# Gated-delta-rule phase: 32x32 block inversion split over all 32 lanes, block products and column sums as 32-wide PE tiles, query norms from squared queries, fill schedule retuned

A Trainium2 kernel in Tile, reviewed for correctness before it was run.

## The reference

~~~python
import jax, jax.numpy as jnp
from jax import lax
import numpy as np
D_MODEL = 1024
BATCH = 1
SEQ = 1024
DEPTH = 1
CHUNK = 64
N_MEM = 256
GDN_HEAD_DIM = 128
GDN_WIDTH = D_MODEL
GDN_HEADS = GDN_WIDTH // GDN_HEAD_DIM
CONV_WIDTH = 4
GLA_HEADS = 4
GLA_KEY_WIDTH = D_MODEL // 2
GLA_VAL_WIDTH = D_MODEL
GLA_KEY_DIM = GLA_KEY_WIDTH // GLA_HEADS
GLA_VAL_DIM = GLA_VAL_WIDTH // GLA_HEADS
GLA_GATE_RANK = 16
GLA_GATE_TAU = 16.0
XATTN_HEADS = 4
XATTN_HEAD_DIM = D_MODEL // XATTN_HEADS
D_FF = 4 * D_MODEL
NORM_EPS = 1e-6
IN_SIZES = (GDN_WIDTH, GDN_WIDTH, GDN_WIDTH, GDN_WIDTH, GDN_HEADS, GDN_HEADS,
            GLA_KEY_WIDTH, GLA_KEY_WIDTH, GLA_VAL_WIDTH, GLA_VAL_WIDTH, GLA_GATE_RANK,
            D_MODEL, D_MODEL)
IN_WIDTH = 4 * GDN_WIDTH + 2 * GDN_HEADS + 2 * GLA_KEY_WIDTH + 2 * GLA_VAL_WIDTH + GLA_GATE_RANK + 2 * D_MODEL
kernel_name = "hybrid_gdn_gla_gated_merge_xattn_sqrelu"
def rmsnorm(x, g):
    xf = x.astype(jnp.float32)
    y = xf * lax.rsqrt(jnp.mean(xf * xf, axis=-1, keepdims=True) + NORM_EPS)
    return (y * g.astype(jnp.float32)).astype(x.dtype)
def l2norm(x):
    return x * lax.rsqrt(jnp.sum(x * x, axis=-1, keepdims=True) + NORM_EPS)
def causal_depthwise_conv(x, w):
    c = x.shape[-1]
    return lax.conv_general_dilated(
        x, w.astype(x.dtype)[:, None, :], window_strides=(1,),
        padding=[(w.shape[0] - 1, 0)], dimension_numbers=("NWC", "WIO", "NWC"),
        feature_group_count=c)
def to_chunks(t, n_heads):
    b, s, _ = t.shape
    return t.reshape(b, s // CHUNK, CHUNK, n_heads, -1).transpose(0, 3, 1, 2, 4)
def scalar_chunks(t):
    b, s, h = t.shape
    return t.reshape(b, s // CHUNK, CHUNK, h).transpose(0, 3, 1, 2)
def from_chunks(t):
    b, h, n, c, d = t.shape
    return t.transpose(0, 2, 3, 1, 4).reshape(b, n * c, h, d)
def gated_delta_rule_chunked(q, k, v, g, beta):
    dk, dv = k.shape[-1], v.shape[-1]
    idx = jnp.arange(CHUNK)
    strict = idx[:, None] > idx[None, :]
    incl = idx[:, None] >= idx[None, :]
    gc = jnp.cumsum(g, axis=-1)
    decay = jnp.exp(jnp.where(incl, gc[..., :, None] - gc[..., None, :], -jnp.inf))
    kk = jnp.einsum('bhnid,bhnjd->bhnij', k, k)
    lower = jnp.where(strict, beta[..., :, None] * kk * decay, 0.0)
    rhs = jnp.concatenate([beta[..., None] * v, (beta * jnp.exp(gc))[..., None] * k], axis=-1)
    sol = lax.linalg.triangular_solve(lower, rhs, left_side=True, lower=True, unit_diagonal=True)
    u, w = sol[..., :dv], sol[..., dv:]
    a_qk = jnp.einsum('bhnid,bhnjd->bhnij', q, k) * decay
    q_dec = q * jnp.exp(gc)[..., None]
    k_dec = k * jnp.exp(gc[..., -1:] - gc)[..., None]
    g_end = jnp.exp(gc[..., -1])
    xs = tuple(jnp.moveaxis(t, 2, 0) for t in (u, w, q_dec, a_qk, k_dec, g_end))
    def step(state, inp):
        u_c, w_c, q_c, a_c, k_c, ge = inp
        delta = u_c - jnp.einsum('bhcd,bhde->bhce', w_c, state)
        o = jnp.einsum('bhcd,bhde->bhce', q_c, state) + jnp.einsum('bhij,bhje->bhie', a_c, delta)
        state = ge[..., None, None] * state + jnp.einsum('bhcd,bhce->bhde', k_c, delta)
        return state, o
    s0 = jnp.zeros(q.shape[:2] + (dk, dv), q.dtype)
    _, o = lax.scan(step, s0, xs)
    return jnp.moveaxis(o, 0, 2)
def gla_chunked(q, k, v, gk):
    dk, dv = k.shape[-1], v.shape[-1]
    idx = jnp.arange(CHUNK)
    incl = idx[:, None] >= idx[None, :]
    bc = jnp.cumsum(gk, axis=-2)
    b_ref = bc[..., CHUNK // 2:CHUNK // 2 + 1, :]
    a_qk = jnp.einsum('bhnid,bhnjd->bhnij', q * jnp.exp(bc - b_ref), k * jnp.exp(b_ref - bc))
    o_intra = jnp.einsum('bhnij,bhnje->bhnie', jnp.where(incl, a_qk, 0.0), v)
    q_dec = q * jnp.exp(bc)
    k_dec = k * jnp.exp(bc[..., -1:, :] - bc)
    g_end = jnp.exp(bc[..., -1, :])
    xs = tuple(jnp.moveaxis(t, 2, 0) for t in (q_dec, o_intra, k_dec, v, g_end))
    def step(state, inp):
        q_c, oi_c, k_c, v_c, ge = inp
        o = jnp.einsum('bhcd,bhde->bhce', q_c, state) + oi_c
        state = ge[..., :, None] * state + jnp.einsum('bhcd,bhce->bhde', k_c, v_c)
        return state, o
    s0 = jnp.zeros(q.shape[:2] + (dk, dv), q.dtype)
    _, o = lax.scan(step, s0, xs)
    return jnp.moveaxis(o, 0, 2)
def setup_inputs(seed: int = 0) -> dict:
    key = jax.random.key(seed)
    ks = iter(jax.random.split(key, 32))
    nrm = lambda shape, scale: jax.random.normal(next(ks), shape, jnp.float32) * scale
    gain = lambda n: 1.0 + nrm((DEPTH, n), 0.02)
    a_log = jnp.log(jax.random.uniform(next(ks), (DEPTH, GDN_HEADS), jnp.float32, 1.0, 16.0))
    dt = jnp.exp(jax.random.uniform(next(ks), (DEPTH, GDN_HEADS), jnp.float32, np.log(1e-3), np.log(1e-1)))
    dt_bias = dt + jnp.log(-jnp.expm1(-dt))
    return {
        "x": nrm((BATCH, SEQ, D_MODEL), 1.0),
        "mem": nrm((BATCH, N_MEM, D_MODEL), 1.0),
        "norm_mix_g": gain(D_MODEL),
        "w_in": nrm((DEPTH, D_MODEL, IN_WIDTH), D_MODEL ** -0.5),
        "gdn_conv_w": nrm((DEPTH, CONV_WIDTH, 3 * GDN_WIDTH), CONV_WIDTH ** -0.5),
        "gdn_a_log": a_log,
        "gdn_dt_bias": dt_bias,
        "gdn_norm_g": gain(GDN_HEAD_DIM),
        "gla_w_gate2": nrm((DEPTH, GLA_GATE_RANK, GLA_KEY_WIDTH), GLA_GATE_RANK ** -0.5),
        "gla_b_gate": nrm((DEPTH, GLA_KEY_WIDTH), 0.1),
        "gla_norm_g": gain(GLA_VAL_DIM),
        "w_branch_gdn": nrm((DEPTH, GDN_WIDTH, D_MODEL), GDN_WIDTH ** -0.5),
        "w_branch_gla": nrm((DEPTH, GLA_VAL_WIDTH, D_MODEL), GLA_VAL_WIDTH ** -0.5),
        "w_out": nrm((DEPTH, D_MODEL, D_MODEL), D_MODEL ** -0.5),
        "norm_xattn_g": gain(D_MODEL),
        "norm_mem_g": gain(D_MODEL),
        "xattn_wq": nrm((DEPTH, D_MODEL, D_MODEL), D_MODEL ** -0.5),
        "xattn_wk": nrm((DEPTH, D_MODEL, D_MODEL), D_MODEL ** -0.5),
        "xattn_wv": nrm((DEPTH, D_MODEL, D_MODEL), D_MODEL ** -0.5),
        "xattn_wo": nrm((DEPTH, D_MODEL, D_MODEL), D_MODEL ** -0.5),
        "norm_mlp_g": gain(D_MODEL),
        "mlp_w1": nrm((DEPTH, D_MODEL, D_FF), D_MODEL ** -0.5),
        "mlp_w2": nrm((DEPTH, D_FF, D_MODEL), D_FF ** -0.5),
        "norm_final_g": 1.0 + nrm((D_MODEL,), 0.02),
    }
def reference(x, mem, norm_mix_g, w_in, gdn_conv_w, gdn_a_log, gdn_dt_bias, gdn_norm_g,
              gla_w_gate2, gla_b_gate, gla_norm_g, w_branch_gdn, w_branch_gla, w_out,
              norm_xattn_g, norm_mem_g, xattn_wq, xattn_wk, xattn_wv, xattn_wo,
              norm_mlp_g, mlp_w1, mlp_w2, norm_final_g):
    dt = x.dtype
    f32 = jnp.float32
    bsz, seq, _ = x.shape
    split_at = [int(v) for v in np.cumsum(IN_SIZES)[:-1]]
    for i in range(DEPTH):
        h = rmsnorm(x, norm_mix_g[i])
        proj = h @ w_in[i].astype(dt)
        (gq, gk_, gv, gz, ga, gb, lq, lk, lv, lr, lgate, gate_a, gate_b) = jnp.split(proj, split_at, axis=-1)
        qkv = jax.nn.silu(causal_depthwise_conv(jnp.concatenate([gq, gk_, gv], -1), gdn_conv_w[i]))
        cq, ck, cv = jnp.split(qkv.astype(f32), [GDN_WIDTH, 2 * GDN_WIDTH], axis=-1)
        q_a = l2norm(to_chunks(cq, GDN_HEADS)) * (GDN_HEAD_DIM ** -0.5)
        k_a = l2norm(to_chunks(ck, GDN_HEADS))
        v_a = to_chunks(cv, GDN_HEADS)
        g_a = -jnp.exp(gdn_a_log[i].astype(f32)) * jax.nn.softplus(ga.astype(f32) + gdn_dt_bias[i].astype(f32))
        beta_a = jax.nn.sigmoid(gb.astype(f32))
        o_a = gated_delta_rule_chunked(q_a, k_a, v_a, scalar_chunks(g_a), scalar_chunks(beta_a))
        o_a = rmsnorm(from_chunks(o_a).astype(dt), gdn_norm_g[i]) * jax.nn.silu(gz.reshape(bsz, seq, GDN_HEADS, GDN_HEAD_DIM))
        y_a = o_a.reshape(bsz, seq, GDN_WIDTH) @ w_branch_gdn[i].astype(dt)
        log_fg = jax.nn.log_sigmoid((lgate @ gla_w_gate2[i].astype(dt)).astype(f32) + gla_b_gate[i].astype(f32)) / GLA_GATE_TAU
        q_b = to_chunks(lq.astype(f32), GLA_HEADS) * (GLA_KEY_DIM ** -0.5)
        k_b = to_chunks(lk.astype(f32), GLA_HEADS)
        v_b = to_chunks(lv.astype(f32), GLA_HEADS)
        o_b = gla_chunked(q_b, k_b, v_b, to_chunks(log_fg, GLA_HEADS))
        o_b = rmsnorm(from_chunks(o_b).astype(dt), gla_norm_g[i]) * jax.nn.silu(lr.reshape(bsz, seq, GLA_HEADS, GLA_VAL_DIM))
        y_b = o_b.reshape(bsz, seq, GLA_VAL_WIDTH) @ w_branch_gla[i].astype(dt)
        merged = jax.nn.sigmoid(gate_a) * y_a + jax.nn.sigmoid(gate_b) * y_b
        x = x + merged @ w_out[i].astype(dt)
        h = rmsnorm(x, norm_xattn_g[i])
        m = rmsnorm(mem.astype(dt), norm_mem_g[i])
        q = (h @ xattn_wq[i].astype(dt)).reshape(bsz, seq, XATTN_HEADS, XATTN_HEAD_DIM)
        k = (m @ xattn_wk[i].astype(dt)).reshape(bsz, -1, XATTN_HEADS, XATTN_HEAD_DIM)
        v = (m @ xattn_wv[i].astype(dt)).reshape(bsz, -1, XATTN_HEADS, XATTN_HEAD_DIM)
        s = jnp.einsum('bshd,bmhd->bhsm', q, k).astype(f32) * (XATTN_HEAD_DIM ** -0.5)
        p = jax.nn.softmax(s, axis=-1).astype(dt)
        o = jnp.einsum('bhsm,bmhd->bshd', p, v).reshape(bsz, seq, D_MODEL)
        x = x + o @ xattn_wo[i].astype(dt)
        h = rmsnorm(x, norm_mlp_g[i])
        x = x + jnp.square(jax.nn.relu(h @ mlp_w1[i].astype(dt))) @ mlp_w2[i].astype(dt)
    return rmsnorm(x, norm_final_g)
_drawn_inputs = setup_inputs
def setup_inputs(seed=0):
    import zlib
    import numpy as np
    out = dict(_drawn_inputs(seed))
    spreads = {}
    factors = {'norm_mix_g': 3.325,
     'gdn_norm_g': 8.0,
     'gla_b_gate': 3.995,
     'gla_norm_g': 8.0,
     'norm_xattn_g': 8.0,
     'norm_mem_g': 8.0,
     'norm_mlp_g': 14.066,
     'norm_final_g': 8.426}
    for name, (base, spread) in spreads.items():
        noise = np.random.default_rng([zlib.crc32(name.encode()), seed]).standard_normal(out[name].shape)
        drawn = base * np.exp(spread * noise) if base else spread * noise
        out[name] = __import__('jax').numpy.asarray(drawn.astype(out[name].dtype))
    for name, factor in factors.items():
        out[name] = (out[name] * factor).astype(out[name].dtype)
    return out
~~~

## The kernel before

This version passed the check below.

Parts that the change does not touch are left out, as marked.

~~~python
import heapq
from collections import defaultdict, deque
from contextlib import ExitStack
import numpy as np
import concourse.bass as bass
import concourse.tile as tile
from concourse import mybir
from concourse.masks import make_identity
F32 = mybir.dt.float32
F32R = mybir.dt.float32r
AF = mybir.ActivationFunctionType
ALU = mybir.AluOpType
AX = mybir.AxisListType
MUL, ADD, SUB = ALU.mult, ALU.add, ALU.subtract
P = 128
D = 1024
T = 1024
NB = 8
MEM = 256
GH = 8
LH = 4
XH = 4
EPS = 1e-6
HALF = 512
NEG = -1.0e30
NFILL = 4
GF = (8, 32, 18, 24, 24, 16, 8)
RAWS = 4
DK = 15
WLO = 3
LA, FLU = 3, 78
RING = 4
SC0, SC1, V0 = 38, 28, 400
SQ = ((27, 0, 28, 9), (25, 8, 24, 0), (19, 30), (9, 17))
DIRP, FW = (6,), 5
DXB = 6
EXB, THB, GLOV, TE = 5, 1, (0, 2, 4, 6), 1
FA, FB, FC, FD, FE, FG, FH, FI = 23, 31, 30, 20, 47, 24, 1, 0
SE = ((0, 0, 0, 0, 0, 0, 0, 0), (0, 1, 0, 1, 1, 1, 0, 1), (0, 1, 0, 1, 0, 1, 0, 0))
FJ = 12
KRAW = 4
LAYW = (("raw", 2048, 3), ("whi", 4096, 2), ("wlo", 4096, 2))
FF = ((24, 24), (24, 24))
HEAD = (0, 1, 2)
EV = (('K2', 1, 'x0'), ('K3', 1, 'kk'), ('V0', 4, 'x1'), ('V1', 1, 's0'), ('V1', 12, 'n0'), ('V2', 12, 's1'), ('V3', 1, 'kv'), ('V3', 4, 'n1'))
LOVU = (5,)
LOV = (0, 2, 5)
def c3(t):
    return t.rearrange("p (c t) -> p c t", t=P)
def bcol(t, n):
    return t.rearrange("p (c t) -> p c t", t=1).broadcast_to([P, t.shape[1], n])
OPCODES = ("Matmult", "Activation", "TensorTensor", "TensorScalarPtr", "DMACopy", "Memset", "TensorCopy", "TensorReduce",
           "Reciprocal", "StreamTranspose", "TensorScalarAffineSelect")
ENGINES = {mybir.EngineType.PE: "tensor", mybir.EngineType.DVE: "vector", mybir.EngineType.Activation: "scalar",
           mybir.EngineType.Pool: "gpsimd", mybir.EngineType.SP: "sync"}
EXTRA = (('k', 'v', 't', 'q'), ('v', 't', 'k', 'q'), ('v', 't', 'k', 'q'), ('v', 't', 'k', 'q'))
QB, FOLDB = 2, 2
SFILL, PFILL, TFILL = 3, (3, 15), (2, 26, 4, 4, 6, 10)
FILL = ((7,), ('z0', 6, 10, 'z6'), (9, 'z3', 'z1', 'z5'), ('z2', 'z4', 'O1', 'O0', 11, 8, 14, 'O3'), ('O2', 'z7', 13, 12))
LASTG = (15, 5)
LAYP = (('PF', 8192, 1), ('k1', 4096, 2), ('NT1', 4096, 2), ('NT0', 4096, 2), ('Pm', 4096, 1), ('dm', 4096, 2), ('k0', 4096, 2), ('kdt0', 4096, 2), ('kdt1', 4096, 2), ('pr', 1024, 1), ('q', 4096, 2))
LAYQ = (('AT', 4096, 2), ('v0', 4096, 2), ('acc', 2048, 2), ('sz', 2048, 2), ('v1', 4096, 2), ('X', 4096, 2))
OUT = "out_0_dram"
HOLD, MARGIN = 0, 0
SOON = 0
ROUNDS, TOP, PAD, WINDOW, LOAD, HORIZON, LAND, RATE = 1, 228656, 128, 3413, 1283, 30000, 2600, 300
ISSUE = 400
HEADIN = ('in_memT_dram', 'in_wk_dram', 'in_wv_dram')
def size(ap):
    n = 1
    for _, w in ap.ap[1:]:
        n *= w
    return n
class Op:
    dma = port = False
    early = 0
    table = 0
    bytes = 0
    def __init__(self, ins, flex):
        eng = self.eng = ENGINES[ins.engine]
        ins_, outs = [[x for x in q if getattr(x, "bass_ap", None) is not None] for q in (ins.ins, ins.outs)]
        n = size(outs[0])
        psum = lambda x: x.bass_ap.tensor.name[:3] in ("pd_", "ps_")
        self.name, self.opcode, self.acc = ins.name, ins.opcode, []
        for w, q in enumerate((ins_, outs)):
            for x in q:
                p = x.ap[0][0]
# ... lines 88 to 95 left out
        sums = ins.opcode == "TensorTensor"
        two = sum(size(x) > 1 and not psum(x) for x in ins_) > 1
        self.flex = flex and sums and two and n > 16
        scalar = n > 1 and any(size(x) == 1 for x in ins_)
        far = [x for x in ins_ + outs if not psum(x) and x.ap[-1][0] * 4 > 64]
        scan = 118 * (getattr(ins, "is_tensor_tensor_scan", None) or False)
        times = {"vector": (150 + scan + n * 1.042 + 60 * scalar, 85, 34, 35), "gpsimd": (290 + n * 1.98 if sums else 160 + n * 0.9, 45, 60, 35)}
        if sums and n <= 16:
            times["gpsimd"] = 430 + n * 152, 45, 60, 35
        if ins.opcode == "TensorReduce":
            times["vector"] = 150 + size(ins_[0]) * 1.042, 85, 34, 35
        if ins.opcode == "StreamTranspose":
            times["vector"] = 1880 if far else 1245, 85, 34, 35
        if ins.opcode == "Memset" and far:
            times["gpsimd"] = 450, 45, 60, 35
        self.times = {e: (d - early, early + own, early + lat) for e, (d, early, own, lat) in times.items()}
        if ins.opcode == "DMACopy":
            self.dma, self.cost, self.own, self.lat = True, ISSUE, LAND, LAND
            self.bytes = n * 4 * outs[0].ap[0][1]
            if ins_[0].bass_ap.tensor.name in HEADIN:
                self.bytes *= RATE / 390
        elif eng == "tensor":
            m = size(ins_[0])
            if ins.is_transpose:
                self.cost = m * 0.85
            elif ins_[0].dtype == F32R:
                self.cost = m * 0.4463 + (4 if m < HALF else 0)
            elif max(m, size(ins_[1])) == 64 or size(ins_[1]) == 32:
                self.cost = 80 if size(ins_[1]) == 64 else 20 + m / 4
            else:
                self.cost = max(m, size(ins_[1])) * 1.667 + 8
            self.own, self.lat = 0, 203
        elif eng == "scalar":
            d = (150 if psum(ins_[0]) else 190) + n * 0.84 + 90 * scalar + n * 0.9 * bool(far)
            broken = any(len(x.ap) > 2 and any(st != x.ap[-1][0] * x.ap[-1][1] for st, _ in x.ap[-2:-1]) for x in ins_ + outs)
            self.cost, self.own, self.lat = d - 100 + 240 * (len(outs) > 1) + 140 * broken, 130, 135
            self.table = {AF.Ln: 1, AF.Exp: 2, AF.Tanh: 6, AF.Silu: 4}.get(ins.func, 0)
        else:
            self.port = eng == "gpsimd" or (n > 16 or two) and not any(psum(x) for x in ins_ + outs)
            self.take(eng)
    def take(self, eng):
        self.eng = eng
        self.cost, self.own, self.lat = self.times[eng]
    def to(self, other, raw):
        if other.eng == self.eng and not self.dma:
            return self.own if raw else 0
        return self.lat + {"tensor": 20, "gpsimd": 45}.get(other.eng, 0)
class Mark:
    eng, port, dma, flex, acc, cost, lat, opcode, bytes, table = "mark", False, False, False, (), 0, 0, "", 0, 0
    def to(self, other, raw):
        return 0
    def __init__(self, pool, at):
        self.pool, self.at = pool, at
class Plan:
    def __init__(self, tc):
        self.tc, self.marks, self.calls, self.early, self.tied = tc, [], [], [], []
        self.ops, self.pools, self.tiles, self.top = [], {}, {}, {"left": [], "right": [], "psum": []}
    def trace(self):
        return self.tc.nc.cur_bb.bb.instructions
    def pool(self, pool, side, bufs):
        below = self.top[side] = [p for p in self.top[side] if p["open"]]
        self.pools[id(pool)] = q = {"side": side, "below": list(below), "tags": {}, "open": True, "bufs": bufs, "pool": pool,
                                    "marks": [m for m in self.marks if (m.pool["side"] == "psum") == (side == "psum")]}
        below.append(q)
        return q
    def close(self, q):
        q["open"] = False
        self.marks.append(Mark(q, len(self.trace())))
    def extent(self, q):
        w = lambda p: sum(n * k for n, k in p["tags"].values())
        base, n = sum(w(b) for b in q["below"]), w(q)
        return (TOP - base - n, TOP - base) if q["side"] == "right" else (base, base + n)
    def tile(self, pool, tag, bufs, name, nbytes):
        q = self.pools[id(pool)]
        n, k = q["tags"].get(tag, (0, 0))
        q["tags"][tag] = max(n, nbytes), max(k, bufs or q["bufs"])
        self.tiles[name] = q, tag, nbytes
    def place(self, name):
        q, tag, nbytes = self.tiles[name]
        lo = self.extent(q)[0]
        for t, (n, k) in q["tags"].items():
            if t == tag:
                return lo, lo + n * k
            lo += n * k
    def depend(self):
        ops = self.ops
        at = {id(o): i for i, o in enumerate(ops)}
        ends, room = {}, {}
        of = {id(q): k for k, q in self.pools.items()}
        for k, q in self.pools.items():
            a, b = self.extent(q)
            over = [m for m in q["marks"] if self.extent(m.pool)[0] < b + PAD and a < self.extent(m.pool)[1] + PAD]
            ends[k] = [at[id(m)] for m in over]
            room[k] = [of[id(m.pool)] for m in over]
        end = {}
        for i, o in enumerate(ops):
# ... lines 192 to 257 left out
        return deps
    def latest(self, deps, at, end):
        ops, n = self.ops, len(self.ops)
        last = [end] * n
# ... lines 262 to 278 left out
    def forward(self, deps, prio):
# ... lines 280 to 303 left out
        def done(us, e, i):
            for u in us:
                ready[u] = max(ready[u], e + (0 if i is None else ops[i].to(ops[u], i in self.raw[u])))
                left[u] -= 1
                if not left[u]:
                    arrive(u)
        def run(i, t):
            o = ops[i]
            if o.port:
# ... lines 313 to 331 left out
        def held(p, i, now):
            return ops[i].cost > HOLD and any(r <= now + HOLD and prio[j] < p - MARGIN for w in ("vector", "flex") for r, j in wait_q[w])
        def take(e, now):
            q, f = now_q[e], now_q["flex"]
# ... lines 336 to 412 left out
    def apply(self, made):
        ins = [i for i in self.trace() if i.engine in ENGINES and i.opcode in OPCODES]
        assert [i.opcode for i in ins] == made[2]
        for q in made[0]:
            for i, j in zip(q, q[1:]):
                self.tc.add_manual_dep(ins[j], ins[i].name, mybir.DependencyInfo(
                    mybir.DependencyClass.NoSync, mybir.DependencyReason.DATA))
class Either:
    def __init__(self, nc, plan, made, name):
        self.nc, self.plan, self.made, self.name = nc, plan, made, name
    def __getattr__(self, op):
# ... lines 424 to 429 left out
class Chip:
    def __init__(self, nc, plan, made):
        self.sync, self.scalar, self.tensor = nc.sync, nc.scalar, nc.tensor
        self.vector, self.gpsimd = (Either(nc, plan, made, e) for e in ("vector", "gpsimd"))
class Planned(Exception):
    pass
class Layer:
# ... lines 437 to 444 left out
    def pool(self, ctx, name, side, bufs=1):
        p = ctx.enter_context(self.tc.tile_pool(name=name, bufs=bufs, side=side, reuse_waits="tile"))
# ... lines 447 to 450 left out
    def made_in(self, pool, shape, dt, tag, name, bufs):
        kw = {} if bufs is None else {"bufs": bufs}
        t = pool.tile(list(shape), dt, tag=tag, name=name, **kw)
        self.plan.tile(pool, tag, bufs, (t if isinstance(t, bass.AP) else t[:]).tensor.name, 4 * int(np.prod(shape[1:])))
        return t
    def room(self, pool, nbytes):
        self.til(pool, [P, nbytes // 4], "room", bufs=1)
    def lay(self, pool, tags):
        for tag, nbytes, bufs in tags:
            self.til(pool, [P, nbytes // 4], tag, bufs=bufs)
    def psd(self):
        return self.made_in(self.ps, [P, HALF], F32, "d", self.name("pd"), 4)
    def pss(self):
        return self.made_in(self.ps, [P, HALF], F32, "s", self.name("ps"), 4)
    def load(self, dst, src):
# ... lines 466 to 515 left out
    def rsqrt(self, pool, v, n):
        nc = self.nc
        y = self.til(pool, [P, max(n, 8)], "rs_y", bufs=2)[:, :n]
        t = self.til(pool, [P, max(n, 8)], "rs_t", bufs=2)[:, :n]
        o = self.til(pool, [P, max(n, 8)], "rs_o", bufs=3)[:, :n]
        nc.gpsimd.tensor_tensor(y, v, self.mhalf[:, :n], ALU.pow)
        nc.vector.tensor_tensor(t, y, y, MUL)
# ... lines 523 to 526 left out
    def split(self, raw, hi, lo, lo_eng=None):
        nc = self.nc
        nc.scalar.activation(hi, raw, AF.Copy)
        (lo_eng or nc.gpsimd).tensor_tensor(lo, raw, hi.bitcast(F32), SUB)
    def wunit(self, wp, src, lo_eng=None):
        hi = self.til(wp, [P, NB, P], "whi", F32R, bufs=2)
        lo = self.til(wp, [P, NB, P], "wlo", F32R, bufs=2)
        for i in range(2):
            s = slice(4 * i, 4 * i + 4)
            raw = self.til(wp, [P, 4, P], "raw", bufs=3)
            self.load(raw, src[:, s])
            self.split(raw, hi[:, s], lo[:, s], lo_eng)
        return hi, lo
    def wpart(self, src, shape, lo_eng=None, lp=None, before=None, rp=None):
# ... lines 541 to 543 left out
            self.til(self.wp, [P] + shape, "wop", F32R, bufs=RING)
        n = 2 if before else 1
        for i in range(n):
            if before:
                before(i)
            s = (slice(None), slice(i * shape[0] // n, (i + 1) * shape[0] // n))
            self.load(raw[s], src[s])
            self.split(raw[s], hi[s], lo[s], lo_eng)
        return hi, lo
    def transpose4(self, srcs):
        pt = self.pss()
        for i, s in enumerate(srcs):
            self.nc.tensor.transpose(pt[:, i * P:(i + 1) * P], s, self.ident)
        return pt
    def slot(self, name, shape=(NB, HALF), dt=F32R):
        pool = self.bp if name[0] == "A" else self.bp2
        return self.til(pool, (P,) + shape, name, dt, bufs=1)
    def colsum(self, out, src, n):
        for i in range(n):
            self.nc.tensor.matmul(out[:, i:i + 1], src[:, i * P:(i + 1) * P], self.ones, start=True, stop=True)
    def rms_cols(self, pool, acc, n, scale=1.0 / D):
        pt = self.pss()
        self.colsum(pt, acc, n)
        v = self.til(pool, [P, 16], "n_v", bufs=2)[:, :n]
        self.nc.vector.tensor_scalar(v, pt[:, :n], scale, EPS, MUL, ADD)
        return self.rsqrt(pool, v, n)
    def rows_of(self, r, n):
        pt = self.pss()
        for i in range(n):
            self.nc.tensor.matmul(pt[:, i * P:(i + 1) * P], r[:, i:i + 1].broadcast_to([P, P]), self.ident,
                                  start=True, stop=True)
        return pt
    def sumsq_add(self, pool, acc, blk, src, eng, tag, bufs):
        nc = self.nc
        if blk == 0:
            nc.scalar.activation(acc, src, AF.Square)
            return
        q = self.til(pool, [P, HALF], tag, bufs=bufs)[:, :src.shape[1]]
        nc.scalar.activation(q, src, AF.Square)
        eng.tensor_tensor(acc, acc, q, ADD)
    def scaled_split(self, pool, src, g, rb, hi, lo, lo_eng, tag, bufs):
        q = self.til(pool, [P, HALF], tag, bufs=bufs)
        self.nc.vector.scalar_tensor_tensor(q, src, g, rb, MUL, MUL)
        self.split(q, hi, lo, lo_eng)
    def consts(self):
        nc, a = self.nc, self.a
        cp = self.cp = self.pool(self.ctx, "const", "left")
        self.room(cp, 160)
        self.ident = self.til(cp, [P, P], "ident")
        make_identity(self.tc.nc, self.ident)
        self.mhalf = self.til(cp, [P, 16], "mhalf")
        nc.vector.memset(self.mhalf, -0.5)
        self.ones = self.til(cp, [P, 1], "ones")
        nc.vector.memset(self.ones, 1.0)
        cols = self.til(cp, [P, 56], "cols")
        nc.scalar.dma_start(cols, a["cols"])
        self.g_mix, self.g_x = cols[:, 0:8], cols[:, 8:16]
        self.g_mem, self.g_mlp = cols[:, 16:24], cols[:, 24:32]
        self.b_gate, self.g_fin = cols[:, 32:36], cols[:, 48:56]
        self.a_log, self.dt_bias = cols[:, 39:40], cols[:, 40:41]
        self.g_gdn, self.g_gla = cols[:, 36:37], cols[:, 37:39]
        self.convw = self.til(cp, [P, 24, 4], "convw")
        nc.sync.dma_start(self.convw, a["convw"])
        self.tm = self.til(cp, [P, NB, 2, GH], "tm")
        self.geg = self.til(cp, [P, NB, GH], "geg")
        self.gneg = self.til(cp, [P, NB, GH], "gneg")
    def phase0(self, xp):
        nc, a = self.nc, self.a
        with ExitStack() as ctx:
            sp = self.pool(ctx, "p0", "right")
            mraw = self.til(sp, [P, NB, MEM], "mraw", bufs=1)
            mT = self.til(sp, [P, 2, NB, MEM], "mT", F32R, bufs=1)
            def mem_piece(i):
                self.load(mraw[:, 2 * i:2 * i + 2], a["memT"][:, 2 * i:2 * i + 2])
                for k in (2 * i, 2 * i + 1):
                    g = self.g_mem[:, k:k + 1]
                    nc.scalar.activation(mT[:, 0, k], mraw[:, k], AF.Copy, scale=g)
                    nc.vector.scalar_tensor_tensor(mT[:, 1, k], mraw[:, k], g, mT[:, 0, k].bitcast(F32), MUL, SUB)
            xs = self.xs = []
            def load_x(half, ks):
                if len(xs) == half:
                    xs.append(self.til(xp, [P, NB, HALF], "x", bufs=2))
                for k in ks:
                    k = slice(2 * k, 2 * k + 2)
                    self.load(xs[half][:, k], a["xT"][:, k, half * HALF:(half + 1) * HALF])
            def sums(src, w):
# ... lines 630 to 634 left out
            def project(which, u):
# ... lines 636 to 641 left out
                yield
                pts = [self.psd() for _ in range(2)]
                for i in range(2):
                    for j in range(2):
                        js = slice(j * P, (j + 1) * P)
                        yield from self.mm3(pts[j][:, :MEM], [((w[i][0][:, k, js], w[i][1][:, k, js]),
                                                               (mT[:, 0, 4 * i + k], mT[:, 1, 4 * i + k]))
                                                              for k in range(4)], i == 0, i == 1)
                for j in range(2):
                    nc.scalar.activation(dst[:, u * 2 + j], pts[j][:, :MEM], AF.Copy)
            def keep(which):
                t = kv[which]
                for i in range(2):
                    x = t[:, 4 * i:4 * i + 4]
                    nc.vector.tensor_tensor(x, x, rm[1].rearrange("p (a b) -> p a b", a=1).broadcast_to([P, 4, MEM]), MUL)
                    nc.sync.dma_start(self.kvd[which][:, 4 * i:4 * i + 4], x)
            def x_norm(half, acc, n):
# ... lines 659 to 772 left out
    BANK = (0, 1, 0, 2, 0, 2, 0)
# ... lines 774 to 953 left out
    def gla_scan(self, sp, AT, kdt, qdec, v, ge, nfill):
        nc = self.nc
        ss = self.til(sp, [P, NB], "ss", bufs=2)
        S = None
        for c in range(NB):
# ... lines 959 to 965 left out
            if c < NB - 1:
# ... lines 967 to 971 left out
                S = S2
# ... lines 973 to 976 left out
        return ss
    def gla_norm(self, sp, v, ss):
        nc = self.nc
        vv = self.til(sp, [P, NB], "vv", bufs=2)
# ... lines 981 to 1106 left out
    def gdn_cols(self, sq):
# ... lines 1108 to 1110 left out
        pt = self.pss()
        nc.tensor.matmul(pt[:, :NB * GH], self.ident[:, P - 1:P].broadcast_to([P, P]), self.tm[:, :, 0], start=True, stop=True)
        last = pt[:, :NB * GH].rearrange("p (c h) -> p c h", h=GH)
        nc.vector.tensor_tensor(k, last, self.tm[:, :, 0], SUB)
        nc.scalar.activation(k, k, AF.Exp)
        nc.scalar.activation(g, last, AF.Exp)
    def gdn_decay(self, sp, h, st):
        nc = self.nc
        dm = st["dm"] = self.til(sp, [P, NB, P], "dm", bufs=2)
        nc.sync.dma_start(dm.rearrange("p a b -> p (a b)"), self.gcd[h:h + 1, :].broadcast_to([P, T]))
        nc.gpsimd.affine_select(dm, dm, pattern=[[0, NB], [1, P]], compare_op=ALU.is_ge, fill=NEG,
                                base=0, channel_multiplier=-1)
        nc.vector.tensor_tensor(dm, dm, self.tm[:, :, 0, h:h + 1].broadcast_to([P, NB, P]), SUB)
        nc.scalar.activation(dm, dm, AF.Exp)
    def sumsq(self, sp, pt, ss):
        for i in range(4):
            jk = self.til(sp, [P, P], "jk", bufs=1)
            self.nc.scalar.activation(jk, pt[:, i * P:(i + 1) * P], AF.Square, accum_out=ss[:, i:i + 1])
    def gdn_keys(self, sp, sq, heads):
        nc = self.nc
        ss = self.til(sq, [P, 2, NB], "ssk", bufs=2)
        for e, (h, st) in enumerate(heads):
            kd = st["kd"] = self.til(sp, [P, NB, P], f"kdt{h // 2 % 2}", bufs=2)
            for g in range(2):
                gs = slice(4 * g, 4 * g + 4)
                pt = self.transpose4([st["k"][:, 4 * g + i, :] for i in range(4)])
                self.sumsq(sq, pt, ss[:, e, gs])
                nc.vector.tensor_tensor(kd[:, gs, :], c3(pt), self.kf[:, gs, h:h + 1].broadcast_to([P, 4, P]), MUL)
                yield
        v, b, nb, vs = (self.til(sq, [P, 2, NB], t, bufs=2) for t in ("vv", "b", "nb", "vs"))
        flat = lambda t: t.rearrange("p a b -> p (a b)")
        nc.vector.tensor_scalar(flat(v), flat(ss), 1.0, EPS, MUL, ADD)
        r = self.rsqrt(sq, flat(v), 2 * NB)
        h = heads[0][0]
# ... lines 1145 to 1150 left out
    def gdn_gram(self, sp, heads):
        nc = self.nc
        for h, st in heads:
            k, dm, nb = st["k"], st["dm"], st["nb"]
            NT = st["NT"] = self.til(sp, [P, NB, P], f"NT{h // 2 % 2}", bufs=2)
            for g in range(2):
                pt = self.pss()
                for i in range(4):
                    kc = k[:, 4 * g + i, :]
                    nc.tensor.matmul(pt[:, i * P:(i + 1) * P], kc, kc, start=True, stop=True)
                for i in range(4):
                    c = 4 * g + i
                    nc.vector.scalar_tensor_tensor(NT[:, c, :], pt[:, i * P:(i + 1) * P], nb[:, c:c + 1], dm[:, c, :],
                                                   MUL, MUL)
                yield
    def gdn_queries(self, sq, heads):
        nc = self.nc
        for e, (h, st) in enumerate(heads):
            k, q, dm = st["k"], st["q"], st["dm"]
            AT = st["AT"] = self.til(sq, [P, NB, P], "AT", bufs=2)
            for g in range(2):
                gs = slice(4 * g, 4 * g + 4)
                pt = self.pss()
                for i in range(4):
                    nc.tensor.matmul(pt[:, i * P:(i + 1) * P], k[:, 4 * g + i, :], q[:, 4 * g + i, :],
                                     start=True, stop=True)
                nc.vector.tensor_tensor(AT[:, gs, :], c3(pt), dm[:, gs, :], MUL)
                yield
    def gdn_qnorm(self, sq, heads):
        nc = self.nc
        ss = self.til(sq, [P, 2, NB], "ssq", bufs=2)
        for e, (h, st) in enumerate(heads):
            for g in range(2):
                pt = self.transpose4([st["q"][:, 4 * g + i, :] for i in range(4)])
                self.sumsq(sq, pt, ss[:, e, 4 * g:4 * g + 4])
                yield
        eq = heads[0][1]["eq"] = self.til(sq, [P, 2, NB], "eq", bufs=2)
        nc.vector.tensor_scalar(eq.rearrange("p a b -> p (a b)"), ss.rearrange("p a b -> p (a b)"),
                                P * EPS, EPS * P * EPS, MUL, ADD)
    def gdn_subst(self, sp, sq, sts):
        nc = self.nc
        C = self.til(sq, [P, 32, 32], "X", bufs=2)
        nc.gpsimd.memset(C[:, :, 16:32], 0.0)
        for e, st in enumerate(sts):
            for b in range(4):
                q = slice(32 * b, 32 * b + 32)
                nc.scalar.activation(C[q, :, 8 * e:8 * e + 8],
                                     st["NT"][q, :, 32 * b:32 * b + 32].rearrange("p u i -> p i u"), AF.Copy)
            for b in range(4):
                q = slice(32 * b, 32 * b + 32)
                nc.gpsimd.memset(st["NT"][q, :, 32 * b:32 * b + 32], 0.0)
        X = self.til(sq, [P, 32, 32], "X", bufs=2)
        nc.vector.transpose(X, C)
        Pm = self.til(sp, [P, 32, 32], "Pm", bufs=1)
        nc.gpsimd.memset(Pm, 0.0)
        nc.gpsimd.memset(Pm.rearrange("p a b -> p (a b)")[:, 0:1024:33], 1.0)
        for c in range(31):
            m, n = 31 - c, c + 1
            pr = self.til(sp, [P, 256], "pr", bufs=1)[:, :m * n].rearrange("p (m n) -> p m n", n=n)
            nc.vector.tensor_tensor(pr, X[:, c + 1:32, c:c + 1].broadcast_to([P, m, n]),
                                    Pm[:, c:c + 1, 0:n].broadcast_to([P, m, n]), MUL)
            nc.vector.tensor_tensor(Pm[:, c + 1:32, 0:n], Pm[:, c + 1:32, 0:n], pr, ADD)
        t1 = self.til(sq, [P, 32, 32], "X", bufs=2)
        nc.vector.transpose(t1, Pm)
        t2 = self.til(sq, [P, 32, 32], "X", bufs=2)
        nc.vector.transpose(t2, Pm.rearrange("p i j -> p j i"))
        PF = self.til(sp, [P, 16, P], "PF", bufs=1)
        nc.gpsimd.memset(PF, 0.0)
        for b in range(4):
            q = slice(32 * b, 32 * b + 32)
            nc.scalar.activation(PF[q, :, q].rearrange("p u i -> p i u"), t2[q, :, 0:16], AF.Copy)
        return PF, t1
    def gdn_inverse(self, sts, PF, t1):
        nc = self.nc
        groups = [(st["NT"], 4 * g, 8 * e + 4 * g) for e, st in enumerate(sts) for g in range(2)]
        for NT, u, v in groups:
            pt = self.pss()
            for i in range(4):
                nc.tensor.matmul(pt[:, i * 96:(i + 1) * 96], NT[:, u + i, :], PF[:, v + i, 0:96], start=True, stop=True)
            nc.scalar.activation(PF[:, v:v + 4, 0:96], pt[:, :384].rearrange("p (a b) -> p a b", a=4), AF.Copy)
        yield
        for e, st in enumerate(sts):
            for b in (3, 2, 1, 0):
                q = slice(32 * b, 32 * b + 32)
                nc.vector.tensor_copy(st["NT"][q, :, q].rearrange("p u i -> p i u"), t1[q, :, 8 * e:8 * e + 8])
        for b in (2, 1, 0):
            q, s = slice(32 * b, 32 * b + 32), slice(32 * b + 32, P)
            n = P - s.start
            pt = self.pss()
            at = len(self.plan.trace())
            for i in range(4):
                for g, (NT, u, v) in enumerate(groups):
                    nc.tensor.matmul(pt[32 * g:32 * g + 32, i * n:(i + 1) * n], PF[:, v + i, q], NT[:, u + i, s],
                                     start=True, stop=True)
            self.plan.tied.append((at, len(self.plan.trace())))
            for g, (NT, u, v) in enumerate(groups):
                y = pt[32 * g:32 * g + 32, :4 * n].rearrange("p (a b) -> p a b", a=4)
                nc.vector.tensor_copy(NT[q, u:u + 4, s], y)
            yield
    def gdn_v(self, sp, u, e, st):
        nc = self.nc
        v = st["v"] = self.til(sp, [P, NB, P], f"v{u % 2}", bufs=2)
        self.load(v.rearrange("p a b -> p (a b)"), self.gd["v", u][e])
        nc.vector.tensor_tensor(v, v, bcol(st["vs"], P), MUL)
    def gdn_scan(self, sp, hs):
        nc = self.nc
        ss = hs[0][1]["ss"] = self.til(sp, [P, 2, NB], "ss", bufs=2)
        for c in range(NB):
            zh, qs, dl, pd = {}, {}, {}, {}
            for h, st in hs:
                k, q, v = st["k"], st["q"], st["v"]
                if c == 0:
                    zh[h] = v[:, 0, :]
                    continue
                pa = self.pss()
                nc.tensor.matmul(pa[:, 0:P], k[:, c, :], st["S"], start=True, stop=True)
                nc.tensor.matmul(pa[:, P:2 * P], q[:, c, :], st["S"], start=True, stop=True)
                zh[h] = self.til(sp, [P, P], "zh", bufs=2)
                nc.vector.scalar_tensor_tensor(zh[h], pa[:, 0:P], self.gneg[:, c, h:h + 1], v[:, c, :], MUL, ADD)
                qs[h] = self.til(sp, [P, P], "qs", bufs=2)
                nc.scalar.activation(qs[h], pa[:, P:2 * P], AF.Copy, scale=self.geg[:, c, h:h + 1])
            if c:
                yield
            for h, st in hs:
                py = self.pss()
                nc.tensor.matmul(py[:, 0:P], st["NT"][:, c, :], zh[h], start=True, stop=True)
                dl[h] = self.til(sp, [P, P], "dl", bufs=2)
                nc.scalar.activation(dl[h], py[:, 0:P], AF.Copy, scale=st["b"][:, c:c + 1])
            yield
            if c < NB - 1:
                for h, st in hs:
                    pd[h] = self.pss()
                    nc.tensor.matmul(pd[h][:, 0:P], st["kd"][:, c, :], dl[h], start=True, stop=True)
                    S2 = self.til(sp, [P, P], "S", bufs=4)
                    if c == 0:
                        nc.vector.tensor_copy(S2, pd[h][:, 0:P])
                    else:
                        nc.vector.scalar_tensor_tensor(S2, st["S"], self.gge[:, c, h:h + 1], pd[h][:, 0:P], MUL, ADD)
                    st["S"] = S2
            for e, (h, st) in enumerate(hs):
                v = st["v"]
                po = self.pss()
                nc.tensor.matmul(po[:, 0:P], st["AT"][:, c, :], dl[h], start=True, stop=True)
                if c == 0:
# ... lines 1295 to 1297 left out
                jk = self.til(sp, [P, P], "jk", bufs=1)
                nc.scalar.activation(jk, v[:, c, :], AF.Square, accum_out=ss[:, e, c:c + 1])
            if c < NB - 1:
                yield
# ... lines 1302 to 1340 left out
    def phase_gdn(self, wp):
        nc, a = self.nc, self.a
        with ExitStack() as ctx:
            sp = self.pool(ctx, "pgdn", "right", bufs=2)
            sq = self.pool(ctx, "pgdn2", "right", bufs=2)
            self.lay(sp, LAYP)
            self.lay(wp, LAYW)
            self.lay(sq, LAYQ)
            sts = [[{}, {}] for _ in range(GH // 2)]
            heads = lambda p: list(zip((2 * p, 2 * p + 1), sts[p]))
            def z_out(u, e):
                def evict(half, pt):
# ... lines 1353 to 1370 left out
            def decay(p):
                for h, st in heads(p):
                    self.gdn_decay(sp, h, st)
            def run(gen, n):
                for _ in gen:
                    self.fill(n)
            self.gdn_cols(sq)
            N = GH // 2
            others(FILL[0])
            decay(0)
            run(near(0), PFILL[0])
            run(self.gdn_gram(sp, heads(0)), PFILL[1])
            PF = self.gdn_subst(sp, sq, sts[0])
            for p in range(N):
                others(FILL[p + 1])
                for e, (h, st) in enumerate(heads(p)):
                    st["q"] = self.til(sp, [P, NB, P], "q", bufs=QB)
                    self.load(st["q"].rearrange("p a b -> p (a b)"), self.gd["q", p][e])
                if p + 1 < N:
                    run(near(p + 1), TFILL[1])
                run(self.gdn_queries(sq, heads(p)), TFILL[0])
                if p + 1 < N:
                    decay(p + 1)
                    run(self.gdn_gram(sp, heads(p + 1)), TFILL[2])
                run(self.sooner(self.gdn_inverse(sts[p], *PF), SOON), TFILL[3])
                if p:
                    for h, _ in heads(p - 1):
                        self.until(f"z{h}")
                    run(self.gdn_out(sp, sq, p - 1, heads(p - 1)), TFILL[4])
                if p + 1 < N:
                    PF = self.gdn_subst(sp, sq, sts[p + 1])
                for e, (h, st) in enumerate(heads(p)):
                    self.gdn_v(sq, p, e, st)
                if p:
                    self.gdn_sums(sq, p - 1, heads(p - 1))
                side = self.gdn_qnorm(sq, heads(p))
                for i, _ in enumerate(self.gdn_scan(sq, heads(p))):
                    if i % 4 == 3:
                        next(side, None)
                    self.fill(SFILL)
                run(side, 0)
                self.gdn_norm(sq, heads(p))
            self.fill(TFILL[5])
            for h, _ in heads(N - 1):
                self.until(f"z{h}")
            run(self.gdn_out(sp, sq, N - 1, heads(N - 1)), 2)
            self.gdn_sums(sq, N - 1, heads(N - 1))
            self.drain()
    NEW = (0, 2, 3, 1, 4, 5, 6)
    def op_tile(self, ops, p):
        if p not in ops:
            n = self.SL[p]
            ops[p] = self.til(self.lp, [P, 2, 4, HALF], n, F32R, bufs=1) if n == "t4" else self.slot(n, (2, 4, HALF))
        return ops[p]
    def put_op(self, ops, p, k, x, eng=None):
        t = self.op_tile(ops, p)
        self.split(x, t[:, 0, k], t[:, 1, k], eng or self.nc.vector)
    def staged(self, sp, src, both=True):
        self.nraw += 1
# ... lines 1430 to 1634 left out
    def phase_attn(self, sp):
# ... lines 1636 to 1704 left out
        def loads(p):
            for k in range(2):
# ... lines 1707 to 1709 left out
                self.put_op(op, p, k, raw)
        def run(name, gen, steps):
            self.push(name, gen)
            for n, f, *arg in steps:
# ... lines 1714 to 1949 left out
    def run(self):
        tc = self.tc
        self.ps = self.ctx.enter_context(tc.tile_pool(name="ps", bufs=4, space=bass.MemoryType.PSUM))
        self.plan.pool(self.ps, "psum", 4)
        dp = self.ctx.enter_context(tc.tile_pool(name="dram", bufs=1, space=bass.MemoryType.DRAM))
        dt = lambda shape, n: dp.tile(list(shape), F32, tag=n, name=n)
# ... lines 1956 to 2032 left out
def _layout(i):
# ... lines 2034 to 2038 left out
    A = {}
# ... lines 2040 to 2089 left out
def kernel(**inputs):
# ... lines 2091 to 2093 left out
    while True:
        nc = bacc.Bacc("TRN2", target_bir_lowering=False, num_devices=1, dynamic_dma_scratch_size=512)
        a = {}
        for name, v in layout.items():
            arrays[f"in_{name}_dram"] = v
            a[name] = nc.dram_tensor(f"in_{name}_dram", v.shape, mybir.dt.from_np(v.dtype), kind="ExternalInput").ap()
        a["out"] = nc.dram_tensor(OUT, (2, D, HALF), F32, kind="ExternalOutput").ap()
# ... lines 2101 to 2110 left out
~~~

## The change

The forward substitution used only 16 of every 32 partitions. The change duplicates the 16 units onto the idle lanes and gives even columns of the inverse to one half and odd columns to the other, which halves `Pm` and the vector work. The diagonal blocks and the products of off-diagonal blocks with them then come from small row- and column-tiled matmuls, in place of a second stream transpose and full-width products. Query norms become a Square followed by a column sum, broadcast rows use the PE transpose, and the filler work moves out of the scan.

~~~diff
--- before.py
+++ after.py
@@ -54,12 +54,12 @@
 ENGINES = {mybir.EngineType.PE: "tensor", mybir.EngineType.DVE: "vector", mybir.EngineType.Activation: "scalar",
            mybir.EngineType.Pool: "gpsimd", mybir.EngineType.SP: "sync"}
 EXTRA = (('k', 'v', 't', 'q'), ('v', 't', 'k', 'q'), ('v', 't', 'k', 'q'), ('v', 't', 'k', 'q'))
 QB, FOLDB = 2, 2
-SFILL, PFILL, TFILL = 3, (3, 15), (2, 26, 4, 4, 6, 10)
-FILL = ((7,), ('z0', 6, 10, 'z6'), (9, 'z3', 'z1', 'z5'), ('z2', 'z4', 'O1', 'O0', 11, 8, 14, 'O3'), ('O2', 'z7', 13, 12))
+SFILL, PFILL, TFILL = 0, (3, 15), (2, 26, 4, 4, 14, 10)
+FILL = ((7,), ('z0', 6, 10, 'z6'), (9, 'O1', 'z3', 'z1', 'z5'), ('z2', 'z4', 'O0', 11, 8, 14, 'O3'), ('O2', 'z7', 13, 12))
 LASTG = (15, 5)
-LAYP = (('PF', 8192, 1), ('k1', 4096, 2), ('NT1', 4096, 2), ('NT0', 4096, 2), ('Pm', 4096, 1), ('dm', 4096, 2), ('k0', 4096, 2), ('kdt0', 4096, 2), ('kdt1', 4096, 2), ('pr', 1024, 1), ('q', 4096, 2))
+LAYP = (('PF', 8192, 1), ('k1', 4096, 2), ('NT1', 4096, 2), ('NT0', 4096, 2), ('Pm', 2048, 1), ('dm', 4096, 2), ('k0', 4096, 2), ('kdt0', 4096, 2), ('kdt1', 4096, 2), ('pr', 1024, 1), ('q', 4096, 2))
 LAYQ = (('AT', 4096, 2), ('v0', 4096, 2), ('acc', 2048, 2), ('sz', 2048, 2), ('v1', 4096, 2), ('X', 4096, 2))
 OUT = "out_0_dram"
 HOLD, MARGIN = 0, 0
 SOON = 0
@@ -120,9 +120,9 @@
                 self.cost = m * 0.85
             elif ins_[0].dtype == F32R:
                 self.cost = m * 0.4463 + (4 if m < HALF else 0)
             elif max(m, size(ins_[1])) == 64 or size(ins_[1]) == 32:
-                self.cost = 80 if size(ins_[1]) == 64 else 20 + m / 4
+                self.cost = 80 if size(ins_[1]) == 64 else 14 if m <= 32 else 20 + m / 4
             else:
                 self.cost = max(m, size(ins_[1])) * 1.667 + 8
             self.own, self.lat = 0, 203
         elif eng == "scalar":
@@ -558,10 +558,14 @@
     def slot(self, name, shape=(NB, HALF), dt=F32R):
         pool = self.bp if name[0] == "A" else self.bp2
         return self.til(pool, (P,) + shape, name, dt, bufs=1)
     def colsum(self, out, src, n):
+        at = len(self.plan.trace())
         for i in range(n):
-            self.nc.tensor.matmul(out[:, i:i + 1], src[:, i * P:(i + 1) * P], self.ones, start=True, stop=True)
+            for j in range(4):
+                o = i * P + 32 * j
+                self.nc.tensor.matmul(out[32 * j:32 * j + 32, i:i + 1], src[:, o:o + 32], self.ones, start=True, stop=True)
+        self.plan.tied.append((at, len(self.plan.trace())))
     def rms_cols(self, pool, acc, n, scale=1.0 / D):
         pt = self.pss()
         self.colsum(pt, acc, n)
         v = self.til(pool, [P, 16], "n_v", bufs=2)[:, :n]
@@ -569,10 +573,9 @@
         return self.rsqrt(pool, v, n)
     def rows_of(self, r, n):
         pt = self.pss()
         for i in range(n):
-            self.nc.tensor.matmul(pt[:, i * P:(i + 1) * P], r[:, i:i + 1].broadcast_to([P, P]), self.ident,
-                                  start=True, stop=True)
+            self.nc.tensor.transpose(pt[:, i * P:(i + 1) * P], r[:, i:i + 1].broadcast_to([P, P]), self.ident)
         return pt
     def sumsq_add(self, pool, acc, blk, src, eng, tag, bufs):
         nc = self.nc
         if blk == 0:
@@ -587,15 +590,18 @@
         self.split(q, hi, lo, lo_eng)
     def consts(self):
         nc, a = self.nc, self.a
         cp = self.cp = self.pool(self.ctx, "const", "left")
-        self.room(cp, 160)
+        self.room(cp, 128)
         self.ident = self.til(cp, [P, P], "ident")
         make_identity(self.tc.nc, self.ident)
         self.mhalf = self.til(cp, [P, 16], "mhalf")
         nc.vector.memset(self.mhalf, -0.5)
         self.ones = self.til(cp, [P, 1], "ones")
         nc.vector.memset(self.ones, 1.0)
+        lane = self.lane = self.til(cp, [P, 2], "lane")
+        for i in range(2):
+            nc.vector.tensor_reduce(lane[:, i:i + 1], self.ident.rearrange("p (b i c) -> p i b c", b=4, i=2)[:, i], AX.XY, ALU.max)
         cols = self.til(cp, [P, 56], "cols")
         nc.scalar.dma_start(cols, a["cols"])
         self.g_mix, self.g_x = cols[:, 0:8], cols[:, 8:16]
         self.g_mem, self.g_mlp = cols[:, 16:24], cols[:, 24:32]
@@ -1175,65 +1181,73 @@
                     nc.tensor.matmul(pt[:, i * P:(i + 1) * P], k[:, 4 * g + i, :], q[:, 4 * g + i, :],
                                      start=True, stop=True)
                 nc.vector.tensor_tensor(AT[:, gs, :], c3(pt), dm[:, gs, :], MUL)
                 yield
-    def gdn_qnorm(self, sq, heads):
-        nc = self.nc
-        ss = self.til(sq, [P, 2, NB], "ssq", bufs=2)
-        for e, (h, st) in enumerate(heads):
-            for g in range(2):
-                pt = self.transpose4([st["q"][:, 4 * g + i, :] for i in range(4)])
-                self.sumsq(sq, pt, ss[:, e, 4 * g:4 * g + 4])
-                yield
+    def gdn_qnorm(self, sq, p, heads):
+        nc = self.nc
+        qq = [self.til(sq, [P, T], f"v{p % 2}", bufs=2) for _ in heads]
+        for x, (h, st) in zip(qq, heads):
+            nc.scalar.activation(x, st["q"].rearrange("p a b -> p (a b)"), AF.Square)
+        pt = self.pss()
+        at = len(self.plan.trace())
+        for e, x in enumerate(qq):
+            self.colsum(pt[:, e * NB:(e + 1) * NB], x, NB)
+        self.plan.tied[-2:] = [(at, len(self.plan.trace()))]
         eq = heads[0][1]["eq"] = self.til(sq, [P, 2, NB], "eq", bufs=2)
-        nc.vector.tensor_scalar(eq.rearrange("p a b -> p (a b)"), ss.rearrange("p a b -> p (a b)"),
-                                P * EPS, EPS * P * EPS, MUL, ADD)
+        nc.vector.tensor_scalar(eq.rearrange("p a b -> p (a b)"), pt[:, :2 * NB], P * EPS, EPS * P * EPS, MUL, ADD)
     def gdn_subst(self, sp, sq, sts):
         nc = self.nc
         C = self.til(sq, [P, 32, 32], "X", bufs=2)
-        nc.gpsimd.memset(C[:, :, 16:32], 0.0)
         for e, st in enumerate(sts):
             for b in range(4):
                 q = slice(32 * b, 32 * b + 32)
                 nc.scalar.activation(C[q, :, 8 * e:8 * e + 8],
                                      st["NT"][q, :, 32 * b:32 * b + 32].rearrange("p u i -> p i u"), AF.Copy)
-            for b in range(4):
-                q = slice(32 * b, 32 * b + 32)
-                nc.gpsimd.memset(st["NT"][q, :, 32 * b:32 * b + 32], 0.0)
+        nc.scalar.activation(C[:, :, 16:32], C[:, :, 0:16], AF.Copy)
         X = self.til(sq, [P, 32, 32], "X", bufs=2)
         nc.vector.transpose(X, C)
-        Pm = self.til(sp, [P, 32, 32], "Pm", bufs=1)
+        Pm = self.til(sp, [P, 32, 16], "Pm", bufs=1)
         nc.gpsimd.memset(Pm, 0.0)
-        nc.gpsimd.memset(Pm.rearrange("p a b -> p (a b)")[:, 0:1024:33], 1.0)
+        for i in range(2):
+            nc.scalar.activation(Pm.rearrange("p a b -> p (a b)")[:, 16 * i:512:33], self.lane[:, i:i + 1].broadcast_to([P, 16]), AF.Copy)
         for c in range(31):
-            m, n = 31 - c, c + 1
+            m, n = 31 - c, c // 2 + 1
             pr = self.til(sp, [P, 256], "pr", bufs=1)[:, :m * n].rearrange("p (m n) -> p m n", n=n)
             nc.vector.tensor_tensor(pr, X[:, c + 1:32, c:c + 1].broadcast_to([P, m, n]),
                                     Pm[:, c:c + 1, 0:n].broadcast_to([P, m, n]), MUL)
             nc.vector.tensor_tensor(Pm[:, c + 1:32, 0:n], Pm[:, c + 1:32, 0:n], pr, ADD)
-        t1 = self.til(sq, [P, 32, 32], "X", bufs=2)
-        nc.vector.transpose(t1, Pm)
-        t2 = self.til(sq, [P, 32, 32], "X", bufs=2)
-        nc.vector.transpose(t2, Pm.rearrange("p i j -> p j i"))
+        t = self.til(sq, [P, 16, 32], "X", bufs=2)
+        nc.vector.transpose(t, Pm.rearrange("p i j -> p j i"))
         PF = self.til(sp, [P, 16, P], "PF", bufs=1)
         nc.gpsimd.memset(PF, 0.0)
-        for b in range(4):
+        return PF, t.rearrange("p n (i u) -> p u n i", i=2)
+    def gdn_inverse(self, sts, PF, t):
+        nc = self.nc
+        groups = [(st["NT"], 4 * g, 8 * e + 4 * g) for e, st in enumerate(sts) for g in range(2)]
+        pd = self.pss()
+        at = len(self.plan.trace())
+        for v in range(16):
+            for b in range(4):
+                q = slice(32 * b, 32 * b + 32)
+                nc.tensor.matmul(pd[q, 32 * v:32 * v + 32], t[:, v], self.ident[:, q], start=True, stop=True)
+        self.plan.tied.append((at, len(self.plan.trace())))
+        pts = {b: self.pss() for b in (2, 1, 0)}
+        at = len(self.plan.trace())
+        for b, pt in pts.items():
             q = slice(32 * b, 32 * b + 32)
-            nc.scalar.activation(PF[q, :, q].rearrange("p u i -> p i u"), t2[q, :, 0:16], AF.Copy)
-        return PF, t1
-    def gdn_inverse(self, sts, PF, t1):
-        nc = self.nc
-        groups = [(st["NT"], 4 * g, 8 * e + 4 * g) for e, st in enumerate(sts) for g in range(2)]
-        for NT, u, v in groups:
-            pt = self.pss()
-            for i in range(4):
-                nc.tensor.matmul(pt[:, i * 96:(i + 1) * 96], NT[:, u + i, :], PF[:, v + i, 0:96], start=True, stop=True)
-            nc.scalar.activation(PF[:, v:v + 4, 0:96], pt[:, :384].rearrange("p (a b) -> p a b", a=4), AF.Copy)
+            for v in range(16):
+                for j in range(b + 1, 4):
+                    r = slice(32 * j, 32 * j + 32)
+                    nc.tensor.matmul(pt[r, 32 * v:32 * v + 32], sts[v // 8]["NT"][q, v % 8, r], t[q, v], start=True, stop=True)
+        self.plan.tied.append((at, len(self.plan.trace())))
+        for b, pt in pts.items():
+            for r in {2: (slice(96, P),), 1: (slice(64, P),), 0: (slice(32, 64), slice(64, P))}[b]:
+                nc.scalar.activation(PF[r, :, 32 * b:32 * b + 32], pt[r].rearrange("p (a b) -> p a b", b=32), AF.Copy)
         yield
-        for e, st in enumerate(sts):
-            for b in (3, 2, 1, 0):
-                q = slice(32 * b, 32 * b + 32)
-                nc.vector.tensor_copy(st["NT"][q, :, q].rearrange("p u i -> p i u"), t1[q, :, 8 * e:8 * e + 8])
+        for b in (3, 2, 1, 0):
+            q = slice(32 * b, 32 * b + 32)
+            for e, st in enumerate(sts):
+                nc.vector.tensor_copy(st["NT"][q, :, q], pd[q, 256 * e:256 * e + 256].rearrange("p (u i) -> p u i", i=32))
         for b in (2, 1, 0):
             q, s = slice(32 * b, 32 * b + 32), slice(32 * b + 32, P)
             n = P - s.start
             pt = self.pss()
@@ -1385,8 +1399,9 @@
                 others(FILL[p + 1])
                 for e, (h, st) in enumerate(heads(p)):
                     st["q"] = self.til(sp, [P, NB, P], "q", bufs=QB)
                     self.load(st["q"].rearrange("p a b -> p (a b)"), self.gd["q", p][e])
+                self.gdn_qnorm(sq, p, heads(p))
                 if p + 1 < N:
                     run(near(p + 1), TFILL[1])
                 run(self.gdn_queries(sq, heads(p)), TFILL[0])
                 if p + 1 < N:
@@ -1402,14 +1417,9 @@
                 for e, (h, st) in enumerate(heads(p)):
                     self.gdn_v(sq, p, e, st)
                 if p:
                     self.gdn_sums(sq, p - 1, heads(p - 1))
-                side = self.gdn_qnorm(sq, heads(p))
-                for i, _ in enumerate(self.gdn_scan(sq, heads(p))):
-                    if i % 4 == 3:
-                        next(side, None)
-                    self.fill(SFILL)
-                run(side, 0)
+                run(self.gdn_scan(sq, heads(p)), SFILL)
                 self.gdn_norm(sq, heads(p))
             self.fill(TFILL[5])
             for h, _ in heads(N - 1):
                 self.until(f"z{h}")
~~~

## The check

The check is the build for the chip, then a run in the instruction-level simulator with its race detector on. The run must end, and the outputs must be finite and agree with the reference within bounds. The ways it can end:

A. it passes
B. a data race: two accesses to the same memory (SBUF, PSUM or DRAM) that nothing orders, a PSUM bank conflict among them
C. a semaphore race: a wait that different increments can meet, or an increment or clear that is not ordered with a wait and can change what the wait sees
D. deadlock or hang: instructions wait on each other for ever, whether the build finds the cycle, the simulator stops, or the run times out
E. NaN or inf turns up in an output or on the way
F. wrong values: finite, but they differ from the reference by more than the check allows
G. a read of memory that was never written or still holds another tile's data, or an access out of bounds
H. the build refuses the kernel: no space, an operand or instruction that the hardware rules do not allow, or a check of the builder such as low-precision accumulation
I. the chip stops the program with an error

## The review, before the run

**Lane split.** `lane[p,i]` is the max of `ident` over columns 32b+16i+c, so it is 1 exactly when (p mod 32)//16 == i. The slice `16 * i:512:33` addresses element 16i+33k, which is row 2k+i, column k. It has 16 entries for both values of i, and the last is 511, in bounds. Half i therefore holds column j = 2n+i.

In the loop, n = c//2+1 covers every j ≤ c. For even c the odd half also touches j = c+1, where row c is still 0, so it adds nothing. `pr` needs at most 15·9 = 135 of its 256 elements.

`C[:, :, 16:32]` copies columns 0:16. The eight preceding activations (two heads, four quadrants) write those fully, so no lane is unwritten.

**Transpose and view.** `t[32b+i, n, 16*half+u]` holds Inv[i, 2n+half]. The view `p n (i u) -> p u n i` makes `t[:, v]` a [128,16,2] pattern whose flat order is j. It serves as a stationary operand: its free dims n and i have steps 32 and 16, and 32 is 16·2, so together they are one dim of step 16. `gdn_cols` already passes a pattern with two free dims as the moving operand, but no visible line does so for the stationary one.

**Diagonal blocks.** `pd[q, 32v:...]` = `t[:, v]`ᵀ @ `ident[:, q]` gives Inv[c,j] at partition 32b+j. That is what the old `t1` copy put into `NT`. All 512 columns and four quadrants are written before the copies read them.

**Off-diagonal products.** `pt[r, ...]` = `NT[q, ., r]`ᵀ @ `t[q, v]` is N[a,b]·D[b]. The evictions cover rows 96:128, 64:128, then 32:64 and 64:128, exactly the rows written. `PF` is memset, so rows ≤ b stay 0, as the back-substitution with K=128 needs. `NT` diagonals no longer need zeroing: only blocks r > q are read until the diagonal copies, and those precede the b loop.

**PSUM banks.** Per the Trainium skill's PSUM page, different row tiles must not write one bank and quadrant together. Each b (row tile) has its own `self.pss()`; within one b the outputs fall in different quadrants. `colsum` uses K=128 and four column quadrants of one bank. Every matmul is `start=True, stop=True`, so cleared written-bits lose no partial sum.

**PSUM slots.** `pd` plus three `pts` take all four "s" buffers, and `pd` stays live across the first `yield`. The `pts` readers precede that yield. The `pd` copies depend only on earlier matmuls and reads of `NT`, not on filler work, so no cycle appears. The tied groups of 64 and 96 matmuls rely on unseen planner code; this place deserves the least trust.

**SBUF slots.** `qq` takes both slots of `v{p % 2}`. The previous holders, v of pair p-2, are last used by `gdn_out` in trip p-1, before trip p calls `gdn_qnorm`. v of pair p follows once the column sums have read `qq`. Tag `X` now has three tiles per pair on two slots: C, X, then t in C's slot. `eq` has two buffers and is needed only until `gdn_norm` in the same trip. `PF` is rewritten only after `gdn_inverse` has been emitted.

**Query norm.** Squares summed over d by `ones` land at token partition and column e·8+c, the old `ss` layout. `tied[-2:]` replaces exactly the two entries that two `colsum` calls append.

**rows_of.** The transpose of a broadcast column gives r[n] in every row, the same as the matmul with the identity, all fp32.

**Space.** `Pm` falls to 2048 bytes, matching [32,16] fp32. `room` drops 32 bytes, which pays for the padded `lane`.

**Schedule.** `O1` still follows 7, 6, 10 and 9 and still precedes `O0`, 11, 8 and 14; only z jobs change places with it. `until` guards the z jobs and `drain` finishes the rest.

**Numerics.** The algebra is unchanged, and the smaller K drops only zero terms.

Chances: A 82%, B 3%, C 1%, D 5%, E 1%, F 3%, G 1%, H 4%, I 0%.
Forecast: A

## The result

The version passed the check. It also gave the right result on a Trainium2 chip.

## Which parts matter

Each of these was run through the same check:

- the change without its part at lines 562 to 574 (from `for i in range(n):`) of the kernel before: passed the check
- the change without its part at lines 1199 to 1235 (from `for b in range(4):`) of the kernel before: read memory that it had not written, or went out of bounds ("RuntimeError: Attempt to read data for sbuf tensor X_862_6237 (id: 612) accessed memory that's potentially conflicting with /   - ex_675_5221 (line 453, ")

## Why

The rewrite holds because every lane and block that the smaller tiles now read has a writer, and every block no longer written or cleared is either zero or not read by the products before it is replaced.

**Idle lanes.** The removed `nc.gpsimd.memset(C[:, :, 16:32], 0.0)` was the only writer of half of `C`. Its replacement is `nc.scalar.activation(C[:, :, 16:32], C[:, :, 0:16], AF.Copy)`, placed after eight activations that fill columns 0:16. One leave-out run decides this. With lines 1199 to 1235 left as they were, the memset at line 1193 is still gone and the copy is absent, and the simulator stopped on a read of a tile of tag `X` that conflicted with `ex_675_5221`. `nc.vector.transpose(X, C)` is the read that fits. The message as printed names neither the columns nor the instruction, so that last step is read from the code.

**Split inverse.** Slice `16 * i:512:33` addresses row 2k+i, column k, so half i holds column 2n+i. With `n = c // 2 + 1`, an even c also gives the odd half column c+1, where row c is still zero, so nothing is added. For an even c, using `c // 2` instead would drop column c of the even half. That slip was not run.

**Blocks no longer cleared.** The old code zeroed the diagonal blocks of `NT`. The new products read only `["NT"][q, v % 8, r]` with r after q. The diagonal copies replace those blocks before the b loop that solves the rest. Blocks below the diagonal are zero through `fill=NEG` and the Exp in `gdn_decay`. The diagonal entries left in `C` do no harm, since the loop reads `X[:, c + 1:32, c:c + 1]`, strictly below it.

**PF.** The diagonal blocks are no longer put into `PF`. `nc.gpsimd.memset(PF, 0.0)` supplies zeros, and the evictions for b = 2, 1, 0 write rows 96:128, 64:128 and 32:128, the rows that the matmuls wrote. A missed eviction would leave zeros that are finite and wrong. That was not run.

**PSUM.** Each b is its own row tile and takes its own bank through `pts = {b: self.pss() for b in (2, 1, 0)}`. Within one bank the outputs of different j fall in different quadrants. With `pd`, four "s" buffers are in use, which is all of them. The readers of `pts` come before the first `yield`, and the `pd` copies need nothing from the filler work.

**Query norms.** `qq` borrows both slots of `v{p % 2}` before `gdn_v` makes the v tiles of pair p, after `gdn_out` and `gdn_sums` of pair p-2. `colsum` puts token sums at column e·8+c, the layout that `ss` had.

**Column sums and rows.** With lines 562 to 574 left as before, the check also passed. The tiled and whole-width sums, and the transpose and the identity matmul, are therefore interchangeable here. If the append to `tied` was part of what was left out, `self.plan.tied[-2:]` then replaced unrelated entries, which would suggest that those ties serve the schedule rather than the values.

The evidence does not settle the parts with no run of their own, among them the new `FILL` order, `SFILL` of 0 and the changed cost of 14 in the planner. It also does not show how much margin the PSUM slots have.

## On a chip

A simulator pass may leave open whether the small row and column tiles collide in a PSUM bank in real timing: the Trainium skill's PSUM page says two row tiles of one mode writing the same bank and quadrant raise an error or silently give wrong sums. The code gives each row tile its own bank, and the reported chip run gave the right result; the check lists a PSUM bank conflict among its races, but nothing shown tells whether that covers two row tiles of TensorE.

## The review in hindsight

The forecast was right. The step that decided it was "The eight preceding activations (two heads, four quadrants) write those fully, so no lane is unwritten": the run with neither the old fill nor the replacing copy failed on a tile of that tag, which shows how much hung on it. The checks of the even and odd columns and of the `PF` rows also stand on printed lines.

One figure is off: "at most 15·9 = 135" for `pr`. At c = 14, m·n is 17·8 = 136. Both are well under 256, so the conclusion is unaffected.

The block argument said `NT` diagonals need no zeroing but did not mention why the blocks below the diagonal are zero in the later K=128 products; `fill=NEG` in `gdn_decay` closes that. The place given least trust, the tied groups, showed no fault.

## What to carry to other kernels

When a change removes a memset, list every later read of those bytes and name the new writer for each; here the removed fill had to be replaced by a copy, and a run with neither failed on a stale read. When a full-width product becomes small tiles, check which zero blocks the old form relied on and who still supplies them. Do not let row tiles of one mode that may run together write the same PSUM bank and quadrant, as the Trainium skill's PSUM page warns; separate banks, as here, are one way.
